# A change to a kernel

A Trainium2 kernel in raw Bass. Each change is traced through the code before it is run; then its result is given, and at the end why.

## The inputs

From the reference program:

~~~python
D_MODEL = 2048
BATCH = 1
SEQ = 256
DEPTH = 1
DEC_BATCH = 8
DEC_SEQ = 8
PAST_LEN = 2048
PAGE_SIZE = 128
MIX = D_MODEL
HEAD_DIM = 64
ATT_WIDTH = MIX // 2
N_HEADS = ATT_WIDTH // HEAD_DIM
SSM_WIDTH = MIX // 4
SSM_GROUP = 16
N_SSM_GROUPS = SSM_WIDTH // SSM_GROUP
SSM_STATE = 64
CONV_CH = MIX // 4
CONV_K = 3
ATT_PATTERNS = ((128, 1), (512, 4), (2048, 16))
ATT_SPAN = 128
ATT_BLOCK = 128
ATT_MAX_WINDOW = 2048
D_FF = -(-8 * D_MODEL // (3 * 256)) * 256
IN_COLS = 3 * ATT_WIDTH + SSM_WIDTH + 3 * CONV_CH
SPLITS = (ATT_WIDTH, 2 * ATT_WIDTH, 3 * ATT_WIDTH, 3 * ATT_WIDTH + SSM_WIDTH,
          3 * ATT_WIDTH + SSM_WIDTH + CONV_CH, 3 * ATT_WIDTH + SSM_WIDTH + 2 * CONV_CH)
DT_MIN = 0.001
DT_MAX = 0.1
RMS_EPS = 1e-6
NEG = -1e30
kernel_name = 'hymba_s5_shortconv_dilated_swa_step'
~~~

The reference program's inputs, by name, type and shape:

~~~text
x_prompt: float32 [1, 256, 2048]
x_sample: float32 [8, 8, 2048]
cache_kv: float32 [1, 8, 2048, 2, 16, 64]
state_conv: float32 [1, 8, 2, 512]
state_ssm_re: float32 [1, 8, 32, 64]
state_ssm_im: float32 [1, 8, 32, 64]
g_mix_norm: float32 [1, 2048]
w_in: float32 [1, 2048, 5120]
ssm_a_re: float32 [1, 32, 64]
ssm_a_im: float32 [1, 32, 64]
ssm_log_dt: float32 [1, 32]
ssm_b_re: float32 [1, 32, 64, 16]
ssm_b_im: float32 [1, 32, 64, 16]
ssm_c_re: float32 [1, 32, 16, 64]
ssm_c_im: float32 [1, 32, 16, 64]
ssm_d: float32 [1, 32, 16]
ssm_w_glu: float32 [1, 512, 512]
ssm_b_glu: float32 [1, 512]
conv_w: float32 [1, 3, 512]
g_out: float32 [1, 2048]
w_out: float32 [1, 2048, 2048]
g_ffn_norm: float32 [1, 2048]
w_gate: float32 [1, 2048, 5632]
w_up: float32 [1, 2048, 5632]
w_down: float32 [1, 5632, 2048]
g_final: float32 [2048]
~~~

## The kernel

This version passes the check below. Parts that the changes do not touch are left out, as marked.

~~~python
import math
from contextlib import ExitStack
import concourse.bass as bass
import numpy as np
from concourse import mybir
ALU = mybir.AluOpType
ACT = mybir.ActivationFunctionType
AX = mybir.AxisListType
F32 = mybir.dt.float32
F32R = mybir.dt.float32r
I32 = mybir.dt.int32
ds = bass.ds
P = 128
D_MODEL, SEQ, DEC_BATCH, DEC_SEQ, PAST_LEN = 2048, 256, 8, 8, 2048
NT = SEQ + DEC_BATCH * DEC_SEQ
KT = D_MODEL // P
N_HEADS, HEAD_DIM = 16, 64
ATT_WIDTH = N_HEADS * HEAD_DIM
SSM_WIDTH = CONV_CH = 512
SSM_GROUP, SSM_STATE = 16, 64
N_GROUPS = SSM_WIDTH // SSM_GROUP
ST = N_GROUPS * SSM_STATE // P
# ... lines 23 to 27 left out
NEG = -1e30
SCALE = HEAD_DIM ** -0.5
PATTERNS = ((128, 1), (512, 4), (2048, 16))
ZQ, ZK, ZV, ZU, ZH, ZGB, ZGC = 0, 8, 16, 24, 28, 32, 36
NF = 8
NC = 4
SL = SEQ + DEC_BATCH * (DEC_SEQ + 1)
# ... lines 35 to 45 stand in the diff
N_IN = IN_COLS // 512 * U_IN
N_OUT = D_MODEL // 512 * U_IN
N_GU = 2 * D_FF // 512 * U_IN
# ... lines 49 to 56 left out
def constants():
    t = np.arange(P) % DEC_SEQ
    past = log_mask(multiplicity(PAST_LEN + t[:, None] - cache_positions()[None, :]))
    new = np.full((P, 2 * DEC_BATCH - 1, DEC_SEQ), NEG, np.float32)
    new[:, DEC_BATCH - 1] = log_mask(multiplicity(t[:, None] - np.arange(DEC_SEQ)[None, :]))
    q = np.arange(P)[:, None]
    first = log_mask(multiplicity(q - np.arange(P)[None, :]))
    second = log_mask(multiplicity(q + P - np.arange(2 * P)[None, :]))
    keep = np.ones((P, SL), np.float32)
# ... lines 66 to 70 left out
C_PROMPT = C_NEW + (2 * DEC_BATCH - 1) * DEC_SEQ
C_KEEP = C_PROMPT + 3 * P
C_END = C_KEEP + SL
# ... lines 74 to 78 left out
        self.eng, self.sem, self.done, self.it, self.per = eng, sem, 0, None, 0
    def value(self):
        return self.done if self.it is None else self.it * self.per + self.done
    def __call__(self, ins, wait=True):
# ... lines 83 to 86 left out
    def enter(self, it, per):
        self.it, self.per, self.start = it, per, self.done
# ... lines 89 to 91 left out
        self.it = None
def build(nc, a, o):
    with ExitStack() as ctx:
        base = (nc.sbuf_base + 63) // 64 * 64
        top = [base]
        def at(name, shape, dt=F32, offset=None):
            return nc.alloc_sbuf_tensor_at(name, shape, dt, offset=base + offset)
# ... lines 99 to 101 left out
            def take(self, name, shape, dt=F32):
                t = at(name, shape, dt, self.pos)
                self.pos += (4 * int(np.prod(shape[1:])) + 31) // 32 * 32
                assert self.pos <= self.end, (name, self.pos, self.end)
                return t
# ... lines 107 to 110 left out
        ZEND = H0 + ZT * NT * 4
        assert base + END <= nc.sbuf_usable_end
        keep = Region(0, X0)
# ... lines 114 to 119 stand in the diff
        halo = keep.take("halo", [P, NC, 2 * DEC_BATCH])
        x1 = at("x1", [P, KT, NT], F32, X0)
        xh = at("xh", [P, KT, NT], F32R, XN0)
# ... lines 123 to 129 left out
        hh = at("hh", [P, FT, NT], F32R, H0)
        hl = at("hl", [P, FT, NT], F32R, H0 + FT * NT * 4)
        hm = at("hm", [P, FT, NT], F32, H0 + FT * NT * 4)
# ... lines 133 to 154 stand in the diff
        h0 = low.take("h0", [P, 2, ST, DEC_BATCH])
# ... lines 156 to 168 stand in the diff
        dec = low.take("dec", [P, 2, SL])
        xr = low.take("xr", [P, 2, SL])
# ... lines 171 to 177 stand in the diff
        bmat = early.take("bmat", [P, 2, ST, 32])
        btmp = early.take("btmp", [P, 4, ST, 32])
        late = Region(SSM0, H0)
        wglu = late.take("wglu", [P, NC, SSM_WIDTH])
        ysig = late.take("ysig", [P, NC, NT])
        ps = ctx.enter_context(nc.psum_tensor("ps", [P, 8, 512], F32))
# ... lines 184 to 199 stand in the diff
                 "out": (a["w_out"], N_IN, 2, U_IN, 5),
                 "gu": (a["w_gu"], N_IN + N_OUT, D_FF // 512, U_IN, 7),
                 "dn": (a["w_dn"], N_IN + N_OUT + N_GU, 2, U_DOWN, 18)}
        PAIRS = 20
        NORMS = [(0, KT, V_MIX), (0, 8, V_OUT), (8, 4, V_OUT + 8), (12, 4, V_OUT + 12), (0, KT, V_FFN), (0, KT, V_FIN)]
        def tiles_before(k):
            return sum(n for _, n, _ in NORMS[:k])
        def norm_source(k, i, n=1):
            if k in (0, 4, 5):
                return x1[:, i:i + n, :]
            first = {1: ZQ, 2: ZU, 3: ZH}[k]
            return z[:, first + i:first + i + n, :]
        score_turn = {}
        for r in range(2):
            for key in [("s", r, g) for g in range(3)] + [("p", r, e) for e in range(2)]:
# ... lines 215 to 221 stand in the diff
        def turn_bank(*key):
            return 2 + turn[key] % 2
        block = ctx.enter_context(nc.Block())
        @block.sync
        def _(sy):
            def weights(which):
                src, first, pairs, units, _ = GEMMS[which]
# ... lines 229 to 234 left out
            for c in range(4):
                sy.dma_start(x1[:, 4 * c:4 * c + 4, :], a["xt"][:, 4 * c:4 * c + 4, :]).then_inc(S["x_in"], 16)
                sy.wait_ge(S["x_in"], 16 * (c + 1))
            sy.dma_start(ident[:], a["consts"][:, 0:P]).then_inc(S["const_in"], 16)
            sy.dma_start(halo[:], a["halo"]).then_inc(S["const_in"], 16)
# ... lines 240 to 252 stand in the diff
            sy.wait_ge(S["unit_done"], SPL + N_IN)
            sy.dma_start(bmat[:], a["ssm_b"]).then_inc(S["ssm_in"], 16)
            sy.dma_start(cmat[:], a["ssm_c"]).then_inc(S["ssm_in"], 16)
# ... lines 256 to 261 left out
            sy.dma_start(o["conv"][:, :, 0:2], cu[:, :, SEQ:SEQ + 2]).then_inc(S["conv_stored"], 16)
            for c in range(NC):
                sy.dma_start(o["conv"][:, c, 2:18].rearrange("p (b j) -> p b j", j=2),
# ... lines 265 to 277 stand in the diff
            sy.wait_ge(S["y_acc"], NC + START)
            sy.dma_start(wglu[:], a["w_glu"]).then_inc(S["glu_in"], 16)
            sy.dma_start(o["state"], ho[:]).then_inc(S["glu_in"], 16)
# ... lines 281 to 292 left out
        def _(act):
# ... lines 294 to 331 left out
            act.wait_ge(S["sin_ready"], 2)
            act.activation(par[:, 14:16, :], par[:, 12:14, :], ACT.Sin).then_inc(S["sin_done"], 1)
            for c in range(6):
# ... lines 335 to 354 stand in the diff
                            lo, hi = (0, P) if t == 0 else (P, 3 * P)
                            act.activation(sp[:, e, lo:hi], sp[:, e, lo:hi], ACT.Exp, bias=pmax[:, 1, 2 * e + t:2 * e + t + 1],
                                           scale=SCALE, accum_out=pmax[:, 2, 2 * e + t:2 * e + t + 1]).then_inc(S["pp_exp"], 1)
                    for g in range(3):
# ... lines 359 to 363 left out
                        act.activation(ptk[:, 4 * g:4 * g + w, :].rearrange("p a n -> p (a n)"), ps[:, b, 0:w * P], ACT.Copy) \
                            .then_inc(S["pt_moved"], 1)
                        if g == 2:
# ... lines 367 to 374 stand in the diff
            act.wait_ge(S["y_acc"], NC + START)
            for c in range(NC):
# ... lines 377 to 419 left out
        def _(dve):
# ... lines 421 to 458 left out
            step = Steps(dve, S["par_step"])
            are, aim, ldt = (vec[:, c:c + ST] for c in (V_ARE, V_AIM, V_DT))
            def arr(i):
                return par[:, i, :]
# ... lines 463 to 489 left out
            v.tensor_scalar(arr(12), arr(4), 3.1415925, -3.1415925, ALU.min, ALU.max).then_inc(S["sin_ready"], 1)
# ... lines 491 to 493 left out
            v.tensor_scalar(arr(13), arr(5), -1.0, math.pi / 2, ALU.mult, ALU.add).then_inc(S["sin_ready"], 1)
            dve.wait_ge(S["sin_done"], 1)
            SIN, COS = 14, 15
            step(v.tensor_tensor(arr(5), arr(COS), arr(COS), ALU.mult))
            step(v.tensor_tensor(arr(6), arr(SIN), arr(SIN), ALU.mult))
# ... lines 499 to 505 stand in the diff
            step(v.tensor_tensor(arr(3), are, are, ALU.mult))
            step(v.tensor_tensor(arr(4), aim, aim, ALU.mult))
            step(v.tensor_tensor(arr(3), arr(3), arr(4), ALU.add))
# ... lines 509 to 524 left out
            v.tensor_tensor(bmat[:, 0], btmp[:, 0], btmp[:, 1], ALU.subtract).then_inc(S["bt_ready"], 1)
            v.tensor_tensor(bmat[:, 1], btmp[:, 2], btmp[:, 3], ALU.add).then_inc(S["bt_ready"], 1)
# ... lines 527 to 546 left out
            for c in range(NC):
                last = v.tensor_tensor(zs(ZH)[:, c], zs(ZGB)[:, c], cas[:, c, :, 0:DEC_SEQ], ALU.mult)
# ... lines 549 to 551 left out
            dve.wait_ge(S["bt_done"], 2)
            for i in range(2):
                v.tensor_copy(bt[:, i].rearrange("p c n -> p (c n)"), ps[:, 6 + i, :]).then_inc(S["bt_moved"], 1)
# ... lines 555 to 561 stand in the diff
                    dve.wait_ge(S["tab_ready"], it * 4 + (i + 1))
                    dve.wait_ge(S["x_proj"], it * 4 + (i + 1))
                    xre, xim = ps[:, 6, 0:SL], ps[:, 7, 0:SL]
# ... lines 565 to 567 left out
                    v.tensor_tensor(tm[:, 3], xre, s_, ALU.mult).then_inc(S["x_rot"], 1)
# ... lines 569 to 580 left out
                    step(v.tensor_tensor(hb[:, b, 0], tm[:, 0], tm[:, 1], ALU.subtract))
                    v.tensor_tensor(hb[:, b, 1], tm[:, 2], tm[:, 3], ALU.add).then_inc(S["ssm_h"], 1)
                    dve.wait_ge(S["ssm_h"], it * 4 + (i + 1) + START)
# ... lines 584 to 603 stand in the diff
                            dve.wait_ge(S["ppt_done"], it * 4 + 2 * r + START)
                        v.tensor_tensor(sp[:, e], ps[:, score_bank("p", r, e), 0:3 * P], const[:, C_PROMPT - P:C_PROMPT + 2 * P], ALU.add) \
                            .then_inc(S["ps_masked"], 1)
                        dve.wait_ge(S["ps_masked"], it * 4 + (2 * r + e + 1) + START)
                        step(v.tensor_reduce(pmax[:, 0, 2 * e:2 * e + 1], sp[:, e, 0:P], AX.X, ALU.max), wait=False)
# ... lines 609 to 617 stand in the diff
                        step(v.tensor_scalar(sp[:, e, 0:P], sp[:, e, 0:P], pmax[:, 3, 2 * e:2 * e + 1], None, ALU.mult), wait=False)
# ... lines 619 to 628 stand in the diff
                step(v.scalar_tensor_tensor(out=yb[:, 0:SEQ], in0=us[:, 0:SEQ], scalar=dcol[:], in1=ps[:, 5, 0:SEQ],
                                            op0=ALU.mult, op1=ALU.add), wait=False)
                tail = lambda x: x.rearrange("p (b s) -> p b s", s=STEP1)[:, :, 1:]
# ... lines 632 to 647 left out
            def x_out(which, it, g):
                _, first, _, units, _ = GEMMS[which]
# ... lines 650 to 692 left out
            norm(5)
        @block.gpsimd
# ... lines 695 to 716 stand in the diff
                    pool.wait_ge(S["po_done"], it * 4 + 2 * r + START)
                    apart()
                    for dst, t in ((qs, ZQ), (ks, ZK)):
                        step(g_.tensor_copy(dst[:].rearrange("p (a n) -> p a n", a=1), z[:, ds(it * 2 + (t + r), 1), 0:SEQ]), wait=False)
# ... lines 721 to 758 stand in the diff
                step(g_.tensor_copy(us[:, 0:SEQ], ub[:, 0:SEQ]), wait=False)
                step(g_.tensor_copy(us[:, SEQ:SL].rearrange("p (b s) -> p b s", s=STEP1)[:, :, 1:],
# ... lines 761 to 772 left out
        def _(pe):
            t_ = nc.tensor
# ... lines 775 to 781 stand in the diff
            def sum_squares(k):
                for c in range(NORMS[k][1] // 4):
# ... lines 784 to 788 left out
            def product(which, ah, al, ready):
                _, first, pairs, units, before = GEMMS[which]
                with pe.Fori(0, pairs) as it:
                    for g in range(2):
                        pe.wait_ge(FREE[g], it + (before + 1))
                        for j in range(units):
                            pe.wait_ge(S["w_lo"], it * (2 * units) + (RAW + first + g * units + j + 1))
                            slot = (g * units + j) % SPL
                            for kk in range(2):
# ... lines 798 to 800 left out
                                for n in range(4):
# ... lines 802 to 805 left out
                                    last = t_.matmul(out, wlo[:, slot, w], ah[:, k, :], start=False, stop=(k == 2 * units - 1))
# ... lines 807 to 813 left out
            for c in range(6):
                cols = slice(P * (c // 2), P * (c // 2) + P) if c < 4 else slice(SEQ, NT)
                for i in range(4):
                    f = 4 * (c % 2) + i
                    last = t_.transpose(ps[0:(P if c < 4 else 64), c, P * i:P * i + P], z[:, ZV + f, cols], ident[:])
                last.then_inc(S["vpt_done"], 1)
            pe.wait_ge(S["bt_ready"], 2)
            for i in range(2):
                for c in range(NC):
                    last = t_.transpose(ps[:, 6 + i, P * c:P * c + P], bmat[:, i, 4 * c:4 * c + 4, :].rearrange("p s n -> p (s n)"), ident[:])
# ... lines 824 to 830 stand in the diff
                    if n < 0:
                        pe.wait_ge(S["ps_masked"], it * 4 + START)
# ... lines 833 to 839 stand in the diff
                    n = turn[key] - 2
                    if n < 0:
# ... lines 842 to 876 stand in the diff
                        score_free(("p", r, e))
                        b, h = score_bank("p", r, e), slice(64 * e, 64 * e + 64)
# ... lines 879 to 907 stand in the diff
                        b = turn_bank("pp", r, e)
# ... lines 909 to 921 stand in the diff
                        pe.wait_ge(S["ssm_static"], it + 1)
                    pe.wait_ge(S["x_rot"], it * 4 + i + START)
# ... lines 924 to 926 left out
                def read_out(i):
                    pe.wait_ge(S["ssm_h"], it * 4 + (i + 1) + START)
                    if i == 0:
                        pe.wait_ge(S["y_acc"], it + START)
                    q = slice(32 * i, 32 * i + 32)
# ... lines 932 to 950 stand in the diff
            pe.wait_ge(S["y_glu"], NC)
            for n in range(NC):
                for k in range(NC):
                    last = t_.matmul(ps[:, n, 0:NT], wglu[:, k, P * n:P * n + P], z[:, ZU + k, :], start=(k == 0), stop=(k == NC - 1))
# ... lines 955 to 976 left out
def kernel(x_prompt, x_sample, cache_kv, state_conv, state_ssm_re, state_ssm_im, g_mix_norm, w_in, ssm_a_re, ssm_a_im,
# ... lines 978 to 981 left out
    arr = np.asarray
    ins = {}
# ... lines 984 to 991 stand in the diff
    gate, up = pack_weights(arr(w_gate)[0]), pack_weights(arr(w_up)[0])
    ins["w_gu"] = np.stack([x.reshape(-1, U_IN, P, UNIT) for x in (gate, up)], axis=1).reshape(-1, P, UNIT)
    ins["w_dn"] = pack_weights(arr(w_down)[0])
    col = lambda x: arr(x).reshape(-1, P).T
# ... lines 996 to 1032 left out
~~~

## The check

Each version is built for the chip and then run in the instruction-level simulator with its race detector on. The run must end, and the outputs must be finite and agree with the reference within bounds. A version can fail by a data race, a semaphore race, a deadlock, NaN or inf, wrong values, a read of memory that it has not written, or a refusal by the build. The simulator fills memory that was never written with NaN and refuses most reads of bytes that still belong to an earlier tile.

## Change 1, to the kernel above

~~~diff
--- before.py
+++ after.py
@@ -35,11 +35,14 @@
 STEP1 = DEC_SEQ + 1
 CL = (SEQ + 2) + DEC_BATCH * (DEC_SEQ + 2)
 START = 1
-ONE_AHEAD = """ps_masked ppt_moved po_moved x_rot y_acc sq_done
+ONE_AHEAD = """ps_masked ppt_moved po_moved x_rot y_acc o_scaled
 o_done po_done c_done pt_done ppt_done ssm_h""".split()
 KEYS_OLD = 768
 KEY_TILES = (KEYS_OLD + 512) // P
 NKEYS = KEY_TILES * P + DEC_BATCH * DEC_SEQ
+KU = 2 * P
+KN = KEY_TILES * P // KU
+TB = 16
 UNIT = 1024
 RAW, SPL = 4, 2
 U_IN, U_DOWN = D_MODEL // 256, D_FF // 256
@@ -114,6 +117,7 @@
         ident = keep.take("ident", [P, P])
         ones = keep.take("ones", [P, P])
         vec = keep.take("vec", [P, V_END])
+        ptmp = at("ptmp", [P, 2, SEQ], F32, keep.pos)
         rstd = keep.take("rstd", [P, NT])
         rtmp = keep.take("rtmp", [P, NT])
         var = keep.take("var", [P, NT])
@@ -133,22 +137,23 @@
         z = at("z", [P, ZT, NT], F32, H0)
         upper = Region(ZEND, END)
         vt = upper.take("vt", [P, KEY_TILES, ATT_WIDTH])
-        kt = upper.take("kt", [P, 4, NF * P])
+        kt = upper.take("kt", [P, 2, NF, KU])
         bt = upper.take("bt", [P, 2, NC, P])
         sq = at("sq", [P, 2, 4, NT], F32, ZEND)
         deadv = Region(H0 + ZV * NT * 4, H0 + ZU * NT * 4)
         ptk = deadv.take("ptk", [P, KEY_TILES + 1, P])
-        qbd = deadv.take("qbd", [P, DEC_BATCH, NF, 2 * DEC_SEQ])
         deadg = Region(H0 + ZGB * NT * 4, ZEND)
         sp = deadg.take("sp", [P, 2, 3 * P])
-        ptp = deadg.take("ptp", [P, 3 * P])
         qs = deadg.take("qs", [P, SEQ])
         ks = deadg.take("ks", [P, SEQ])
         vs = deadg.take("vs", [P, 2, P])
         low = Region(XN0, H0)
         const = low.take("const", [P, C_END - P])
-        sall = low.take("sall", [P, 2, NKEYS])
-        sk = low.take("sk", [P, 2, 4 * P])
+        sall = low.take("sall", [P, NKEYS])
+        qst = low.take("qst", [P, 2, NF, 32])
+        osb = low.take("osb", [P, 2 * P])
+        base1 = low.take("base1", [P, 2, ST, TB])
+        base16 = low.take("base16", [P, 2, ST, TB + 1])
         vp = low.take("vp", [P, 2, ATT_WIDTH])
         vn = low.take("vn", [P, ATT_WIDTH])
         cmat = low.take("cmat", [P, 2, ST, 32])
@@ -156,13 +161,14 @@
         ho = low.take("ho", [P, 2, ST, STEP1])
         par = low.take("par", [P, 30, ST])
         pari = low.take("pari", [P, 2, ST], I32)
-        smax = low.take("smax", [P, 4, 2])
+        smax = low.take("smax", [P, 6])
         pmax = low.take("pmax", [P, 4, 4])
         us = low.take("us", [P, SL])
         bs = low.take("bs", [P, 2, P])
         cs = low.take("cs", [P, 2, 4, 32])
+        ptp = low.take("ptp", [P, 2, 3 * P])
         dcol = low.take("dcol", [P, 1])
-        magc = low.take("magc", [P, 1])
+        magc = low.take("magc", [P, 2])
         SSM0 = low.pos
         tabc = low.take("tabc", [P, 2, SL])
         tabs = low.take("tabs", [P, 2, SL])
@@ -171,7 +177,6 @@
         gr = low.take("gr", [P, 2, SL])
         tm = low.take("tm", [P, 4, SL])
         hb = low.take("hb", [P, 2, 2, SL])
-        ptmp = low.take("ptmp", [P, 4, P])
         early = Region(SSM0, H0)
         cu = early.take("cu", [P, NC, CL])
         ca = early.take("ca", [P, NC, CL])
@@ -184,16 +189,16 @@
         names = """x_in const_in vec_in ssm_in glu_in kv_stored conv_stored stored
         ones_set sq_ready sq_used var_ready root_ready rstd_step rstd_ready m_ready m_hi m_lo
         w_hi w_lo unit_done free0 free1 h_hi h_lo y_ready y_step
-        vpt_done vp_moved conv_done statics_zero par_step par_exp bt_ready bt_done bt_moved
-        sin_ready sin_done qbd_ready pool_step dve_step
-        k_used v_used sk_moved sq_done s_masked s_max p_exp p_norm pt_done pt_moved o_done o_moved
+        vpt_done vp_moved conv_done par_step turn_ready bt_ready bt_done bt_moved
+        sin_ready sin_done q_zero q_ready pool_step dve_step
+        k_used v_used s_masked s_max p_exp pt_done pt_moved o_done o_scaled o_turned o_moved
         q_static ps_done ps_masked ps_max pp_exp pp_norm ppt_done ppt_moved po_done po_moved
         ssm_static tab_ready x_proj x_rot ssm_h c_done y_acc y_glu glu_done glu_sig mixed_done""".split()
-        names += [f"raw_in{i}" for i in range(RAW)] + [f"k_in{i}" for i in range(4)]
+        names += [f"raw_in{i}" for i in range(RAW)] + [f"k_in{i}" for i in range(2)]
         names += [f"v_in{i}" for i in range(KEY_TILES)]
         S = {n: ctx.enter_context(nc.semaphore(n)) for n in names}
         RAW_IN = [S[f"raw_in{i}"] for i in range(RAW)]
-        K_IN = [S[f"k_in{i}"] for i in range(4)]
+        K_IN = [S[f"k_in{i}"] for i in range(2)]
         V_IN = [S[f"v_in{i}"] for i in range(KEY_TILES)]
         FREE = [S["free0"], S["free1"]]
         GEMMS = {"in": (a["w_in"], 0, IN_COLS // 1024, U_IN, 0),
@@ -215,7 +220,7 @@
                 score_turn[key] = len(score_turn)
         turn = {}
         for r in range(2):
-            for key in [("sq", r, g) for g in range(3)] + [("pt", r, g) for g in range(3)] + [("pp", r, e) for e in range(2)]:
+            for key in [("pt", r, g) for g in range(3)] + [("pp", r, e) for e in range(2)]:
                 turn[key] = len(turn)
         def score_bank(*key):
             return score_turn[key] % 2
@@ -240,13 +245,13 @@
             weights("in")
             def load_k(n, j):
                 sy.wait_ge(S["k_used"], n + (j + 1))
-                sy.dma_start(kt[:, j % 4, :], a["ck"][ds(n + j, 1), :, :].rearrange("a p n -> p (a n)")).then_inc(K_IN[j % 4], 16)
+                sy.dma_start(kt[:, j % 2], a["ck"][ds(n + j, 1), :, :].rearrange("a p (f k) -> p (a f) k", f=NF)).then_inc(K_IN[j % 2], 16)
             def load_v(n, j):
                 sy.wait_ge(S["v_used"], n + (j + 1))
                 slot = j % KEY_TILES
                 sy.dma_start(vt[:, slot, :], a["cv"][ds(n + j, 1), :, :].rearrange("a p n -> p (a n)")).then_inc(V_IN[slot], 16)
             sy.wait_ge(S["sq_used"], KT)
-            for j in range(4):
+            for j in range(2):
                 load_k(0, j)
             for j in range(KEY_TILES):
                 load_v(0, j)
@@ -265,13 +270,12 @@
                              cu[:, c, SEQ + 2:CL].rearrange("p (b s) -> p b s", s=DEC_SEQ + 2)[:, :, DEC_SEQ:]) \
                     .then_inc(S["conv_stored"], 16)
             def cache(it, last):
-                n = it * (2 * KEY_TILES)
                 for r in range(2):
-                    for j in range(KEY_TILES * r + 4, KEY_TILES * (r + 1) + (0 if last and r else 4)):
-                        load_k(n, j)
+                    for j in range(KN * r + 2, KN * (r + 1) + (0 if last and r else 2)):
+                        load_k(it * (2 * KN), j)
                     if not (last and r):
                         for j in range(KEY_TILES * (r + 1), KEY_TILES * (r + 2)):
-                            load_v(n, j)
+                            load_v(it * (2 * KEY_TILES), j)
             with sy.Fori(0, NC - 1) as it:
                 cache(it, False)
             cache(NC - 1, True)
@@ -335,20 +339,19 @@
                 act.wait_ge(S["vpt_done"], c + 1)
                 dst = vp[:, c // 2, 512 * (c % 2):512 * (c % 2) + 512] if c < 4 else vn[0:64, 512 * (c - 4):512 * (c - 3)]
                 act.activation(dst, ps[0:(P if c < 4 else 64), c, :], ACT.Copy).then_inc(S["vp_moved"], 1)
+            act.wait_ge(S["q_zero"], 1)
+            def queries(it, r):
+                act.wait_ge(S["k_used"], it * (2 * KN) + (2 if r == 0 else 2 + KN))
+                for e in range(2):
+                    h = slice(64 * e, 64 * e + 64)
+                    for i in range(2):
+                        act.activation(qst[h, r, i:NF:2, 16 * i + 8 * e:16 * i + 8 * e + 8],
+                                       z[h, ZQ + i:ZQ + NF:2, ds(it * 16 + (SEQ + 8 * r), 8)], ACT.Copy).then_inc(S["q_ready"], 1)
             with act.Fori(0, NC) as it:
                 for r in range(2):
-                    for g in range(3):
-                        k = 3 * r + g
-                        w = 512 if g < 2 else 256
-                        act.wait_ge(S["k_used"], it * (2 * KEY_TILES) + (4 + KEY_TILES * r + min(4 * (g + 1), KEY_TILES)))
-                        act.wait_ge(S["sq_done"], it * 6 + max(k - 1, 0) + START)
-                        b = score_bank("s", r, g)
-                        act.activation(sk[:, k % 2, 0:w], ps[:, b, 0:w], ACT.Copy).then_inc(S["sk_moved"], 1)
-                        if g == 2:
-                            act.activation(sk[0:64, k % 2, 256:384], ps[0:64, b, 256:384], ACT.Copy).then_inc(S["sk_moved"], 1)
+                    queries(it, r)
                     act.wait_ge(S["s_max"], it * 2 + (r + 1))
-                    act.activation(sall[:, r], sall[:, r], ACT.Exp, bias=smax[:, 1, r:r + 1], scale=SCALE,
-                                   accum_out=smax[:, 2, r:r + 1]).then_inc(S["p_exp"], 1)
+                    act.activation(sall[:], sall[:], ACT.Exp, bias=smax[:, 3:4], scale=SCALE, accum_out=smax[:, 4:5]).then_inc(S["p_exp"], 1)
                     for e in range(2):
                         for t in range(2):
                             act.wait_ge(S["ps_max"], it * 4 + (2 * r + e + 1))
@@ -367,8 +370,8 @@
                             act.activation(ptk[0:64, KEY_TILES, :], ps[0:64, b, 256:384], ACT.Copy).then_inc(S["pt_moved"], 1)
                     for e in range(2):
                         act.wait_ge(S["ppt_done"], it * 4 + (2 * r + e + 1) + START)
-                        act.wait_ge(S["po_done"], it * 4 + (2 * r + e) + START)
-                        act.activation(ptp[:], ps[:, turn_bank("pp", r, e), 0:3 * P], ACT.Copy).then_inc(S["ppt_moved"], 1)
+                        act.wait_ge(S["po_done"], it * 4 + (2 * r) + START)
+                        act.activation(ptp[:, e], ps[:, turn_bank("pp", r, e), 0:3 * P], ACT.Copy).then_inc(S["ppt_moved"], 1)
                     act.wait_ge(S["po_done"], it * 4 + (2 * r + 2) + START)
                     act.activation(z[:, ds(it * 2 + r, 1), 0:SEQ].rearrange("p a n -> p (a n)"), ps[:, 4, 0:SEQ], ACT.Copy) \
                         .then_inc(S["po_moved"], 1)
@@ -499,7 +502,8 @@
             step(v.tensor_tensor(arr(5), arr(5), arr(6), ALU.add))
             step(v.tensor_scalar(arr(5), arr(5), -0.5, 1.5, ALU.mult, ALU.add))
             step(v.tensor_tensor(arr(COS), arr(COS), arr(5), ALU.mult))
-            step(v.tensor_tensor(arr(SIN), arr(SIN), arr(5), ALU.mult))
+            v.tensor_tensor(arr(SIN), arr(SIN), arr(5), ALU.mult).then_inc(S["turn_ready"], 1)
+            dve.wait_ge(S["turn_ready"], 1)
             step(v.tensor_tensor(arr(7), arr(MAG), arr(COS), ALU.mult))
             step(v.tensor_scalar(arr(7), arr(7), -1.0, None, ALU.add))
             step(v.tensor_tensor(arr(8), arr(MAG), arr(SIN), ALU.mult))
@@ -555,7 +559,7 @@
             dve.wait_ge(S["conv_stored"], 16 * (1 + NC))
             with dve.Fori(0, NC) as it:
                 step = Steps(dve, S["dve_step"])
-                step.enter(it, 75)
+                step.enter(it, 79)
                 def scan(i):
                     b = i % 2
                     c_, s_ = tabc[:, b, :], tabs[:, b, :]
@@ -584,20 +588,24 @@
                     step(v.tensor_copy(ho[:, :, ds(it * 4 + i, 1), :],
                                        hb[:, b, :, SEQ - 1:SL:STEP1].rearrange("p a (c k) -> p a c k", c=1)))
                 for r in range(2):
-                    dve.wait_ge(S["pt_done"], it * 6 + START)
+                    dve.wait_ge(S["pt_done"], it * 6 + 3 * r + START)
                     for g in range(3):
-                        dve.wait_ge(S["sq_done"], it * 6 + (3 * r + g + 1) + START)
-                        b = turn_bank("sq", r, g)
+                        dve.wait_ge(S["k_used"], it * (2 * KN) + (2 + KN * r + min(2 * (g + 1), KN)))
+                        b = score_bank("s", r, g)
                         w = 512 if g < 2 else 256
                         c0 = C_PAST - P + 512 * g
-                        v.tensor_tensor(sall[:, r, 512 * g:512 * g + w], ps[:, b, 0:w], const[:, c0:c0 + w], ALU.add) \
+                        v.tensor_tensor(sall[:, 512 * g:512 * g + w], ps[:, b, 0:w], const[:, c0:c0 + w], ALU.add) \
                             .then_inc(S["s_masked"], 1)
+                        if g == 1:
+                            dve.wait_ge(S["s_masked"], it * 8 + (4 * r + 2))
+                            step(v.tensor_reduce(smax[:, 0:1], sall[:, 0:1024], AX.X, ALU.max), wait=False)
                     new = C_NEW - P + 8 * (DEC_BATCH - 1 - r)
-                    v.tensor_tensor(sall[:, r, KEY_TILES * P:NKEYS], ps[:, b, 256:320], const[:, ds(it * -16 + new, 64)], ALU.add) \
+                    v.tensor_tensor(sall[:, KEY_TILES * P:NKEYS], ps[:, b, 256:320], const[:, ds(it * -16 + new, 64)], ALU.add) \
                         .then_inc(S["s_masked"], 1)
                     dve.wait_ge(S["s_masked"], it * 8 + (4 * r + 4))
-                    step(v.tensor_reduce(smax[:, 0, r:r + 1], sall[:, r], AX.X, ALU.max))
-                    v.tensor_scalar(smax[:, 1, r:r + 1], smax[:, 0, r:r + 1], -SCALE, None, ALU.mult).then_inc(S["s_max"], 1)
+                    step(v.tensor_reduce(smax[:, 1:2], sall[:, 1024:NKEYS], AX.X, ALU.max))
+                    step(v.tensor_tensor(smax[:, 2:3], smax[:, 0:1], smax[:, 1:2], ALU.max))
+                    v.tensor_scalar(smax[:, 3:4], smax[:, 2:3], -SCALE, None, ALU.mult).then_inc(S["s_max"], 1)
                     for e in range(2):
                         dve.wait_ge(S["ps_done"], it * 4 + (2 * r + e + 1))
                         if e == 0:
@@ -609,9 +617,6 @@
                         step(v.tensor_reduce(pmax[:, 0, 2 * e + 1:2 * e + 2], sp[:, e, P:3 * P], AX.X, ALU.max))
                         v.tensor_scalar(pmax[:, 1, 2 * e:2 * e + 2], pmax[:, 0, 2 * e:2 * e + 2], -SCALE, None, ALU.mult) \
                             .then_inc(S["ps_max"], 1)
-                    dve.wait_ge(S["p_exp"], it * 2 + (r + 1))
-                    step(v.reciprocal(smax[:, 3, r:r + 1], smax[:, 2, r:r + 1]))
-                    v.tensor_scalar(sall[:, r], sall[:, r], smax[:, 3, r:r + 1], None, ALU.mult).then_inc(S["p_norm"], 1)
                     dve.wait_ge(S["pp_exp"], it * 8 + (4 * r + 4))
                     step(v.reciprocal(pmax[:, 3, :], pmax[:, 2, :]))
                     for e in range(2):
@@ -619,10 +624,16 @@
                         v.tensor_scalar(sp[:, e, P:3 * P], sp[:, e, P:3 * P], pmax[:, 3, 2 * e + 1:2 * e + 2], None, ALU.mult) \
                             .then_inc(S["pp_norm"], 1)
                     scan(2 * r)
+                    dve.wait_ge(S["p_exp"], it * 2 + (r + 1))
+                    step(v.reciprocal(smax[:, 5:6], smax[:, 4:5]))
                     dve.wait_ge(S["o_done"], it * 2 + (r + 1) + START)
+                    v.tensor_scalar(osb[:], ps[:, 4, 0:2 * P], smax[:, 5:6], None, ALU.mult).then_inc(S["o_scaled"], 1)
+                    dve.wait_ge(S["o_turned"], it * 2 + (r + 1))
                     for e in range(2):
-                        src = ps[64 * e:64 * e + 64, 4, 0:P].rearrange("p (f n) -> p f n", f=NF)[:, :, 8 * e:8 * e + 8]
-                        v.tensor_copy(z[64 * e:64 * e + 64, 0:NF, ds(it * 16 + (SEQ + 8 * r), 8)], src).then_inc(S["o_moved"], 1)
+                        for i in range(2):
+                            src = ps[64 * e:64 * e + 64, 4, 2 * P + P * i:3 * P + P * i].rearrange("p (c n) -> p c n", n=32)
+                            v.tensor_copy(z[64 * e:64 * e + 64, i:NF:2, ds(it * 16 + (SEQ + 8 * r), 8)],
+                                          src[:, :, 16 * i + 8 * e:16 * i + 8 * e + 8]).then_inc(S["o_moved"], 1)
                     scan(2 * r + 1)
                 dve.wait_ge(S["c_done"], it * 4 + 4 + START)
                 yb = z[:, ds(it + ZU, 1), :].rearrange("p a n -> p (a n)")
@@ -695,22 +706,47 @@
         def _(pool):
             g_ = nc.gpsimd
             step = Steps(pool, S["pool_step"])
+            pool.wait_ge(S["turn_ready"], 1)
+            g_.memset(qst[:], 0.0).then_inc(S["q_zero"], 1)
+            def powers(c_, s_):
+                k = 1
+                while k < TB:
+                    ck_, sk_ = (x[:, :, k - 1:k].to_broadcast([P, ST, k]) for x in (c_, s_))
+                    q = [ptmp[:, j // 2, P * (j % 2):P * (j % 2) + ST * k].rearrange("p (s n) -> p s n", n=k) for j in range(4)]
+                    step(g_.tensor_tensor(q[0], c_[:, :, 0:k], ck_, ALU.mult), wait=False)
+                    step(g_.tensor_tensor(q[1], s_[:, :, 0:k], sk_, ALU.mult), wait=False)
+                    step(g_.tensor_tensor(q[2], c_[:, :, 0:k], sk_, ALU.mult), wait=False)
+                    step(g_.tensor_tensor(q[3], s_[:, :, 0:k], ck_, ALU.mult))
+                    step(g_.tensor_tensor(c_[:, :, k:2 * k], q[0], q[1], ALU.subtract), wait=False)
+                    step(g_.tensor_tensor(s_[:, :, k:2 * k], q[2], q[3], ALU.add))
+                    k *= 2
+                q0, q1 = (ptmp[:, j, :].rearrange("p (s n) -> p s n", n=TB) for j in range(2))
+                step(g_.tensor_tensor(q0, c_, c_, ALU.mult), wait=False)
+                step(g_.tensor_tensor(q1, s_, s_, ALU.mult))
+                step(g_.tensor_tensor(q0, q0, q1, ALU.add))
+                step(g_.tensor_scalar(q0, q0, -0.5, 1.5, ALU.mult, ALU.add))
+                step(g_.tensor_tensor(c_, c_, q0, ALU.mult), wait=False)
+                step(g_.tensor_tensor(s_, s_, q0, ALU.mult))
+            for j in range(2):
+                step(g_.tensor_copy(base1[:, j, :, 0:1], par[:, 15 - j, :].rearrange("p (s n) -> p s n", n=1)))
+            powers(base1[:, 0], base1[:, 1])
+            step(g_.tensor_copy(base16[:, :, :, 1:2], base1[:, :, :, TB - 1:TB]), wait=False)
+            for j, one in ((0, 1.0), (1, 0.0)):
+                step(g_.memset(base16[:, j, :, 0:1], one))
+            powers(base16[:, 0, :, 1:], base16[:, 1, :, 1:])
+            step(g_.memset(us[:], 0.0))
+            pool.wait_ge(S["bt_moved"], 2)
             pool.wait_ge(S["vp_moved"], 6)
             pool.wait_ge(S["kv_stored"], 16)
-            step(g_.memset(qbd[:], 0.0))
-            for e in range(2):
-                for b in range(DEC_BATCH):
-                    g_.tensor_copy(qbd[64 * e:64 * e + 64, b, :, 8 * e:8 * e + 8],
-                                   z[64 * e:64 * e + 64, ZQ:ZQ + NF, SEQ + 8 * b:SEQ + 8 * b + 8]).then_inc(S["qbd_ready"], 1)
-                pool.wait_ge(S["qbd_ready"], DEC_BATCH * (e + 1))
-            step(g_.memset(us[:], 0.0))
-            pool.wait_ge(S["bt_moved"], 2)
             pool.wait_ge(S["conv_stored"], 16 * (1 + NC))
+            for x, one in ((tabc, 1.0), (tabs, 0.0)):
+                for b in range(2):
+                    step(g_.memset(x[:, b, SEQ:SL].rearrange("p (b s) -> p b s", s=STEP1)[:, :, 0:1], one))
             before = step.done
             with pool.Fori(0, NC) as it:
                 step = Steps(pool, S["pool_step"])
                 step.done = before
-                step.enter(it, 252)
+                step.enter(it, 44)
                 def apart():
                     pool.wait_ge(S["kv_stored"], 16)
                 def heads(r):
@@ -721,38 +757,23 @@
                     g_.tensor_copy(vs[:], vp[:, :, ds(it * (2 * P) + r * P, P)]).then_inc(S["q_static"], 1)
                 def table(i):
                     b = i % 2
+                    c_, s_ = tabc[:, b, :], tabs[:, b, :]
+                    tile = ds(it * 4 + i, 1)
+                    step(g_.tensor_copy(magc[:, b:b + 1], par[:, 1, tile]))
                     pool.wait_ge(S["ssm_h"], it * 4 + max(i - 1, 0) + START)
-                    apart()
-                    c_, s_ = tabc[:, b, :], tabs[:, b, :]
-                    column = lambda k: par[:, k, ds(it * 4 + i, 1)]
-                    step(g_.tensor_copy(c_[:, 0:1], column(15)), wait=False)
-                    step(g_.tensor_copy(s_[:, 0:1], column(14)), wait=False)
-                    step(g_.tensor_copy(magc[:], column(1)))
-                    k = 1
-                    while k < SEQ:
-                        ck_, sk_ = (x[:, k - 1:k].to_broadcast([P, k]) for x in (c_, s_))
-                        step(g_.tensor_tensor(ptmp[:, 0, 0:k], c_[:, 0:k], ck_, ALU.mult), wait=False)
-                        step(g_.tensor_tensor(ptmp[:, 1, 0:k], s_[:, 0:k], sk_, ALU.mult), wait=False)
-                        step(g_.tensor_tensor(ptmp[:, 2, 0:k], c_[:, 0:k], sk_, ALU.mult), wait=False)
-                        step(g_.tensor_tensor(ptmp[:, 3, 0:k], s_[:, 0:k], ck_, ALU.mult))
-                        step(g_.tensor_tensor(c_[:, k:2 * k], ptmp[:, 0, 0:k], ptmp[:, 1, 0:k], ALU.subtract), wait=False)
-                        step(g_.tensor_tensor(s_[:, k:2 * k], ptmp[:, 2, 0:k], ptmp[:, 3, 0:k], ALU.add))
-                        k *= 2
-                    q0, q1 = (ptmp[:, 2 * j:2 * j + 2, :].rearrange("p a n -> p (a n)") for j in range(2))
-                    step(g_.tensor_tensor(q0, c_[:, 0:SEQ], c_[:, 0:SEQ], ALU.mult), wait=False)
-                    step(g_.tensor_tensor(q1, s_[:, 0:SEQ], s_[:, 0:SEQ], ALU.mult))
-                    step(g_.tensor_tensor(q0, q0, q1, ALU.add))
-                    step(g_.tensor_tensor(dec[:, b, :], const[:, C_KEEP - P:C_END - P], magc[:].to_broadcast([P, SL]), ALU.mult), wait=False)
-                    step(g_.tensor_scalar(q0, q0, -0.5, 1.5, ALU.mult, ALU.add))
-                    for x, one in ((c_, 1.0), (s_, 0.0)):
+                    step(g_.tensor_tensor(dec[:, b, :], const[:, C_KEEP - P:C_END - P], magc[:, b:b + 1].to_broadcast([P, SL]), ALU.mult), wait=False)
+                    near = [base1[:, j, tile, :].to_broadcast([P, TB, TB]) for j in range(2)]
+                    far = [base16[:, j, tile, 0:TB].rearrange("p c (a b) -> p (c a) b", b=1).to_broadcast([P, TB, TB]) for j in range(2)]
+                    cq, sq_, q0, q1 = (x.rearrange("p (a b) -> p a b", b=TB) for x in (c_[:, 0:SEQ], s_[:, 0:SEQ], ptmp[:, 0], ptmp[:, 1]))
+                    step(g_.tensor_tensor(cq, far[0], near[0], ALU.mult), wait=False)
+                    step(g_.tensor_tensor(sq_, far[1], near[0], ALU.mult), wait=False)
+                    step(g_.tensor_tensor(q0, far[1], near[1], ALU.mult), wait=False)
+                    step(g_.tensor_tensor(q1, far[0], near[1], ALU.mult), wait=False)
+                    for j, x in enumerate((c_, s_)):
                         slots = x[:, SEQ:SL].rearrange("p (b s) -> p b s", s=STEP1)
-                        first, scale = (y[:, 0:DEC_SEQ].rearrange("p (a s) -> p a s", a=1).to_broadcast([P, DEC_BATCH, DEC_SEQ])
-                                        for y in (x, q0))
-                        step(g_.tensor_tensor(slots[:, :, 1:], first, scale, ALU.mult), wait=False)
-                        step(g_.memset(slots[:, :, 0:1], one), wait=one == 0.0)
-                    step(g_.tensor_tensor(c_[:, 0:SEQ], c_[:, 0:SEQ], q0, ALU.mult), wait=False)
-                    last = g_.tensor_tensor(s_[:, 0:SEQ], s_[:, 0:SEQ], q0, ALU.mult)
-                    last.then_inc(S["tab_ready"], 1)
+                        step(g_.tensor_copy(slots[:, :, 1:], base1[:, j, tile, 0:DEC_SEQ].to_broadcast([P, DEC_BATCH, DEC_SEQ])), wait=j == 1)
+                    step(g_.tensor_tensor(cq, cq, q0, ALU.subtract), wait=False)
+                    g_.tensor_tensor(sq_, sq_, q1, ALU.add).then_inc(S["tab_ready"], 1)
                 pool.wait_ge(S["y_acc"], it + START)
                 apart()
                 ub = z[:, ds(it + ZU, 1), :].rearrange("p a n -> p (a n)")
@@ -775,7 +796,7 @@
             pe.sem_inc(S["unit_done"], SPL)
             pe.sem_inc(S["free0"], 1)
             pe.sem_inc(S["free1"], 1)
-            pe.sem_inc(S["k_used"], 4)
+            pe.sem_inc(S["k_used"], 2)
             pe.sem_inc(S["v_used"], KEY_TILES)
             for name in ONE_AHEAD:
                 pe.sem_inc(S[name], START)
@@ -824,7 +845,6 @@
                 last.then_inc(S["bt_done"], 1)
             pe.wait_ge(S["bt_moved"], 2)
             pe.wait_ge(S["vp_moved"], 6)
-            pe.wait_ge(S["qbd_ready"], 2 * DEC_BATCH)
             with pe.Fori(0, NC) as it:
                 def score_free(key):
                     n = score_turn[key] - 2
@@ -833,7 +853,7 @@
                         return
                     kind, r, g = next(k for k, m in score_turn.items() if m == n)
                     if kind == "s":
-                        pe.wait_ge(S["sk_moved"], it * 8 + (4 * r + (g + 1 if g < 2 else 4)))
+                        pe.wait_ge(S["s_masked"], it * 8 + (4 * r + (g + 1 if g < 2 else 4)))
                     else:
                         pe.wait_ge(S["ps_masked"], it * 4 + (2 * r + g + 1) + START)
                 def turn_free(key):
@@ -842,35 +862,27 @@
                         pe.wait_ge(S["ppt_moved"], it * 4 + START)
                         return
                     kind, r, g = next(k for k, m in turn.items() if m == n)
-                    if kind == "sq":
-                        pe.wait_ge(S["s_masked"], it * 8 + (4 * r + (g + 1 if g < 2 else 4)))
-                    elif kind == "pt":
+                    if kind == "pt":
                         pe.wait_ge(S["pt_moved"], it * 8 + (4 * r + (g + 1 if g < 2 else 4)))
                     else:
                         pe.wait_ge(S["ppt_moved"], it * 4 + (2 * r + g + 1) + START)
                 def scores(r, g):
                     score_free(("s", r, g))
                     b = score_bank("s", r, g)
-                    q = lambda f: qbd[:, ds(it * 2 + r, 1), f, :].rearrange("p a n -> p (a n)")
-                    for j in range(4 * g, min(4 * g + 4, KEY_TILES)):
-                        n = KEY_TILES * r + j
-                        pe.wait_ge(K_IN[n % 4], it * (16 * 2 * KEY_TILES // 4) + 16 * (n // 4 + 1))
-                        for f in range(NF):
-                            col = P * (j - 4 * g) + 16 * f
-                            last = t_.matmul(ps[:, b, col:col + 16], kt[:, n % 4, P * f:P * f + P], q(f), start=True, stop=True)
-                        last.then_inc(S["k_used"], 1)
-                        if j == KEY_TILES - 2:
-                            for f in range(NF):
-                                t_.matmul(ps[0:64, b, 256 + 16 * f:272 + 16 * f], z[:, ZK + f, SEQ:NT], q(f), start=True, stop=True)
-                def turn_scores(r, g):
-                    turn_free(("sq", r, g))
-                    b, k = turn_bank("sq", r, g), (3 * r + g) % 2
-                    pe.wait_ge(S["sk_moved"], it * 8 + (4 * r + (g + 1 if g < 2 else 4)))
-                    for i in range(4 if g < 2 else 2):
-                        last = t_.transpose(ps[:, b, P * i:P * i + P], sk[:, k, P * i:P * i + P], ident[:])
+                    if g == 0:
+                        pe.wait_ge(S["q_ready"], it * 8 + 4 * (r + 1))
+                    def heads(cols, keys):
+                        for i in range(2):
+                            for c in range(4):
+                                last = t_.matmul(ps[32 * c:32 * c + 32, b, cols], qst[:, r, 2 * c + i, :], keys(2 * c + i),
+                                                 start=(i == 0), stop=(i == 1), tile_position=(0, 32 * c))
+                        return last
                     if g == 2:
-                        last = t_.transpose(ps[:, b, 256:320], sk[0:64, k, 256:384], ident[0:64, 0:64])
-                    last.then_inc(S["sq_done"], 1)
+                        heads(slice(KU, KU + NT - SEQ), lambda f: z[:, ZK + f, SEQ:NT])
+                    for u in range(2 * g, min(2 * g + 2, KN)):
+                        n = KN * r + u
+                        pe.wait_ge(K_IN[n % 2], it * (16 * KN) + 16 * (n // 2 + 1))
+                        heads(slice(KU * (u - 2 * g), KU * (u - 2 * g) + KU), lambda f: kt[:, n % 2, f, :]).then_inc(S["k_used"], 1)
                 def prompt_scores(r):
                     pe.wait_ge(S["q_static"], it * 2 + (r + 1))
                     for e in range(2):
@@ -879,29 +891,33 @@
                         t_.matmul(ps[:, b, 0:P], qs[h, 0:P], ks[h, 0:P], start=True, stop=True)
                         t_.matmul(ps[:, b, P:3 * P], qs[h, P:2 * P], ks[h, :], start=True, stop=True).then_inc(S["ps_done"], 1)
                 def probabilities(r):
-                    pe.wait_ge(S["p_norm"], it * 2 + (r + 1))
+                    pe.wait_ge(S["p_exp"], it * 2 + (r + 1))
                     for g in range(3):
                         turn_free(("pt", r, g))
                         b = turn_bank("pt", r, g)
                         for i in range(4 if g < 2 else 2):
                             n = 4 * g + i
-                            last = t_.transpose(ps[:, b, P * i:P * i + P], sall[:, r, P * n:P * n + P], ident[:])
+                            last = t_.transpose(ps[:, b, P * i:P * i + P], sall[:, P * n:P * n + P], ident[:])
                         if g == 2:
-                            last = t_.transpose(ps[0:64, b, 256:384], sall[:, r, KEY_TILES * P:NKEYS], ident[:])
+                            last = t_.transpose(ps[0:64, b, 256:384], sall[:, KEY_TILES * P:NKEYS], ident[:])
                         last.then_inc(S["pt_done"], 1)
                     pe.wait_ge(S["po_moved"], it * 2 + r + START)
                     for j in range(KEY_TILES + 1):
                         pe.wait_ge(S["pt_moved"], it * 8 + (4 * r + (j // 4 + 1 if j < KEY_TILES else 4)))
                         if j < KEY_TILES:
                             pe.wait_ge(V_IN[j], it * 32 + 16 * (r + 1))
-                        for f in range(NF):
-                            w = slice(P * f, P * f + P)
-                            lhs, rhs = (vt[:, j, w], ptk[:, j, 16 * f:16 * f + 16]) if j < KEY_TILES else \
-                                (vn[0:64, w], ptk[0:64, j, 16 * f:16 * f + 16])
-                            last = t_.matmul(ps[:, 4, 16 * f:16 * f + 16], lhs, rhs, start=(j == 0 and f == 0),
-                                             stop=(j == KEY_TILES), skip_group_check=True)
+                        for c in range(4):
+                            rows, w = slice(0, P if j < KEY_TILES else 64), slice(2 * P * c, 2 * P * c + 2 * P)
+                            vals = vt[:, j, w] if j < KEY_TILES else vn[0:64, w]
+                            last = t_.matmul(ps[32 * c:32 * c + 32, 4, 0:2 * P], ptk[rows, j, 32 * c:32 * c + 32], vals,
+                                             start=(j == 0), stop=(j == KEY_TILES), tile_position=(0, 32 * c))
                         last.then_inc(S["v_used"] if j < KEY_TILES else S["o_done"], 1)
-                def prompt_probabilities(r):
+                def turn_output(r):
+                    pe.wait_ge(S["o_scaled"], it * 2 + (r + 1) + START)
+                    for i in range(2):
+                        last = t_.transpose(ps[:, 4, 2 * P + P * i:3 * P + P * i], osb[:, P * i:P * i + P], ident[:])
+                    last.then_inc(S["o_turned"], 1)
+                def turn_prompt(r):
                     for e in range(2):
                         pe.wait_ge(S["pp_norm"], it * 4 + (2 * r + e + 1))
                         turn_free(("pp", r, e))
@@ -909,13 +925,13 @@
                         for i in range(3):
                             last = t_.transpose(ps[:, b, P * i:P * i + P], sp[:, e, P * i:P * i + P], ident[:])
                         last.then_inc(S["ppt_done"], 1)
-                        if e == 0:
-                            pe.wait_ge(S["o_moved"], it * 4 + (2 * r + 2))
+                def prompt_output(r):
+                    for e in range(2):
                         pe.wait_ge(S["ppt_moved"], it * 4 + (2 * r + e + 1) + START)
                         h = slice(64 * e, 64 * e + 64)
-                        t_.matmul(ps[h, 4, 0:P], vs[:, 0, h], ptp[:, 0:P], start=True, stop=True)
-                        t_.matmul(ps[h, 4, P:SEQ], vs[:, 0, h], ptp[:, P:SEQ], start=True, stop=False)
-                        t_.matmul(ps[h, 4, P:SEQ], vs[:, 1, h], ptp[:, SEQ:3 * P], start=False, stop=True) \
+                        t_.matmul(ps[h, 4, 0:P], vs[:, 0, h], ptp[:, e, 0:P], start=True, stop=True)
+                        t_.matmul(ps[h, 4, P:SEQ], vs[:, 0, h], ptp[:, e, P:SEQ], start=True, stop=False)
+                        t_.matmul(ps[h, 4, P:SEQ], vs[:, 1, h], ptp[:, e, SEQ:3 * P], start=False, stop=True) \
                             .then_inc(S["po_done"], 1)
                 def project(i):
                     if i == 0:
@@ -932,19 +948,17 @@
                     t_.matmul(ps[q, 5, 0:SL], cs[:, 0, i, :], hb[:, i % 2, 0], start=True, stop=False)
                     t_.matmul(ps[q, 5, 0:SL], cs[:, 1, i, :], hb[:, i % 2, 1], start=False, stop=True).then_inc(S["c_done"], 1)
                 for r in range(2):
+                    for g in range(3):
+                        scores(r, g)
+                    prompt_scores(r)
                     project(2 * r)
-                    scores(r, 0)
-                    scores(r, 1)
-                    turn_scores(r, 0)
-                    scores(r, 2)
-                    turn_scores(r, 1)
-                    turn_scores(r, 2)
                     if r:
                         read_out(1)
-                    prompt_scores(r)
                     probabilities(r)
+                    turn_prompt(r)
                     project(2 * r + 1)
-                    prompt_probabilities(r)
+                    turn_output(r)
+                    prompt_output(r)
                     read_out(2 * r)
                 read_out(3)
             pe.wait_ge(S["glu_in"], 32)
@@ -984,8 +998,8 @@
     ins["xt"] = np.concatenate([features(arr(x_prompt)[0]), features(arr(x_sample).reshape(-1, D_MODEL))], axis=2)
     pos = cache_positions()
     kv = arr(cache_kv)[0]
-    ck = kv[:, pos, 0].reshape(DEC_BATCH, KEY_TILES, P, NF, P)
-    ins["ck"] = ck.transpose(0, 1, 4, 3, 2).reshape(-1, P, NF * P)
+    ck = kv[:, pos, 0].reshape(DEC_BATCH, KN, KU, NF, P)
+    ins["ck"] = ck.transpose(0, 1, 4, 3, 2).reshape(-1, P, NF * KU)
     ins["cv"] = kv[:, pos, 1].reshape(-1, P, ATT_WIDTH)
     ins["w_in"] = pack_weights(arr(w_in)[0])
     ins["w_out"] = pack_weights(arr(w_out)[0])
~~~

### Trace

1. The hunks, in diff order.
- Constants: KU=256, KN=5, TB=16; `o_scaled` replaces `sq_done` in ONE_AHEAD.
- SBUF: `ptmp` [P,2,256] laid at `keep.pos` over rstd/rtmp; `kt` two slots; `qbd`, `sk` gone; `sall` single; `qst`, `osb`, `base1`, `base16` new; `ptp` doubled in low; `smax` six columns; `magc` two.
- Semaphores: q_zero, q_ready, o_scaled, o_turned, turn_ready added; K_IN two.
- Sync: K loads in units of 256 keys.
- Scalar: `queries`; exp on `sall`; `ptp[:, e]`.
- Vector: 79 steps, split maximum, scaling on the output, `osb`, copies out of bank 4 columns 256:512.
- Pool: rotation tables from two power tables, 44 steps.
- PE: column-tiled scores and values, `turn_output`, `turn_prompt`, `prompt_output`, new order.
- Host: `ck` repacked.

2. Does low still fit? Before SSM0, 10752+4096=14848 bytes leave and 5376+2048+1024+2048+2176+3072=15744 arrive, so SSM0 moves up 896. `ptmp` (2048) leaves the end, a net fall of 1152. From SSM0, low holds 5·2624+5248+5248=23616; early holds 5408+5408+4096+8192=23104. Both lie inside the earlier end. `kt` stays at 16384 bytes.

3. Step counts. Vector: each r adds the early reduce and the `ALU.max` combine, 2·2=4, so 75+4=79. Pool: the old table had 3+48+5+4+1=61 steps, 244 in four, plus 4 in `heads`, leaving 4 of 252 elsewhere. The new table has 1+1+4+2+1=9, so 36+4+4=44. Both agree.

4. K ring. `k_used` starts at 2 and `load_k` waits for `n + (j + 1)`, so unit j needs unit j-2 consumed. Each slot gets five loads per trip: PE waits `it * (16 * KN) + 16 * (n // 2 + 1)`; trip 1, n=0 wants 96, which is 80+16. The last call stops at j=9. Balanced.

5. Scores. `qst[:, r, 2 * c + i, :]` is [128,32], nonzero only at columns 16i+8e, and i=1 accumulates onto i=0 in quadrant c. Zeros from the other parity leave each row right. Row 32c+16i+8e+t keeps t = row mod 8 for the mask. A second `start` in the bank clears bits, but that half's earlier group is closed. In g=2 the new keys go to 256:320 before unit 4, so the unit's `k_used` covers them. Vector waits 2+{2,4,5}+5r+10it.

6. Could `qst` be rewritten while PE reads it? `queries` waits for k_used 10it+2 (r=0) or 10it+7, after all earlier units; `q_ready` gives 4 per r against `it * 8 + 4 * (r + 1)`. Zeroing precedes through `q_zero`.

7. Single `sall`: Vector now waits `pt_done ... it * 6 + 3 * r + START`, the transposes of the previous r, themselves after the exp. `smax[:,0]` and `[:,1]` are both covered by the step wait before the combine. `smax[:,5]` is written by a waited step before `osb`.

8. The removed `qbd_ready` wait also carried `kv_stored`, needed before `ptk` overwrites V. Is that lost? `prompt_scores(r)` waits for `q_static`, which Pool issues after its own `kv_stored` wait, and it comes before `probabilities`, whose transposes feed `ptk`. The order holds.

9. Tables. base1[b]=(b+1)θ, base16[a]=16aθ; `far`·`near` gives (16a+b+1)θ, with cos = cc−ss and sin = sc+cs, as coded. Slot-zero columns are set once and never overwritten. `powers` uses at most 16·8=128 columns per quarter of `ptmp`. The wait at j==1 covers q0, q1, cq and sq_ before the final pair. `ptmp` shares bytes with rstd/rtmp; the first use follows turn_ready, after the first norm on Vector as far as `par` lying in the low region shows. The norm body is left out.

10. Deadlock? PE runs scores, prompt_scores, project(2r), read_out(1) at r=1, probabilities, turn_prompt, project(2r+1), turn_output. Vector's `scan(0)` needs project(0), and `o_done` comes before project(1), which needs only scan(0)'s x_rot. `scan(1)` follows o_moved and project(1). read_out stays in the order 0,1,2,3. No cycle shows in the printed lines.

11. Banks 2 and 3: turn now has 10 keys, each freed by the key two before; the pp at key 3 follows pt at 1, and trip wrap waits `ppt_moved` for the whole trip. `ptp[:, e]` waits for `po_done` at 4it+2r+START, both earlier e.

12. Bank 4 holds three things: the sample output in 0:256, its transpose in 256:512, and the prompt output in 0:256. Vector's scaling read is closed by `pe.wait_ge(S["o_scaled"], ...)`. Vector's next access is the copy out of `ps[64 * e:64 * e + 64, 4, 2 * P + P * i:3 * P + P * i]`, four instructions after `o_turned`. The old PE code waited `o_moved` before the prompt matmuls; that wait is removed. What else orders them?

13. Following it at it=0, r=0: PE issues the transposes (o_turned=1), then `prompt_output(0)`, whose only wait before its first matmul is `ppt_moved` ≥ 1+START. Scalar raises that after `ppt_done`, from `turn_prompt`, and `po_done` ≥ START, already met. Neither depends on o_moved. PE therefore writes `ps[h, 4, 0:P]` on partitions 0–63 while Vector reads columns 256:512 of the same bank and partitions. Columns are disjoint, so values are not overwritten, but the Trainium skill's PSUM page says two engines on one bank and quadrant collide whatever columns they touch. The same holds at r=1 and every trip. Scalar's `po_moved` read of bank 4 is likewise unordered against these copies.

14. Could timing keep them apart? `ppt_moved` is normally complete by then, since turn_prompt precedes project(2r+1) and the wait for o_scaled, so PE goes straight from transposes into matmuls just as Vector wakes. No semaphore separates them.

15. The remaining value path: `osb` is freed by o_turned; the transposed row 16i+8e at partitions 64e goes to feature 2c+i, which is right. The counts, layouts and arithmetic hold. The main fault found is the bank-4 overlap of PE writes with Vector reads, met in the first trip. Its bytes do not overlap, so a detector looking only at bytes would pass it; with bank conflicts counted, the forecast is a data race.

Verdict before the run: it fails with a data race (chance of passing: 35 in 100).

### Result

The version failed with a data race.

~~~text
PsumBankConflict: PSUM bank conflict (core 0): DVE READ(ps) and the earlier PE WRITE(ps) both use PSUM bank 4, partitions 0-31, and nothing orders them: the earlier instruction is PE instruction #2090 and engine DVE is only synchronized with PE instructions through #2087.
Prior Instruction I-5013 :  PE Matmult out=[dt.float32@ps_set+2176:[[4096, 64], [1, 128]]] in=[dt.float32@ptp_96_set+256:[[768, 128], [1, 128]], dt.float32@vs_77_set+128:[[256, 128], [1, 64]]] start_tensor_calc=False stop_tensor_calc=True tile_size=(128, 64) tile_position=(0, 0)  update:S[po_done]++1
Current Instruction I-2943 : DVE TensorCopy out=[dt.float32@z_68_set:R[DVE_tmp_2950][[12800, 64], [640, 4], [1, 8]]] in=[dt.float32@ps_set+2304:[[4096, 64], [32, 4], [1, 8]]]  update:S[o_moved]++1
~~~

## Trying a fix

Steps 12 to 14 found it. I-5013, the matmul raising `po_done`, writes bank 4 from `ptp`; I-2943, the copy raising `o_moved`, reads it. The message's #2090 against #2087 shows that DVE's `o_turned` wait does not cover that matmul. PE needs the removed wait back, recounted for four copies per r.

~~~diff
--- before.py
+++ after.py
@@ -927,4 +927,5 @@
                         last.then_inc(S["ppt_done"], 1)
                 def prompt_output(r):
+                    pe.wait_ge(S["o_moved"], it * 8 + 4 * (r + 1))
                     for e in range(2):
                         pe.wait_ge(S["ppt_moved"], it * 4 + (2 * r + e + 1) + START)
~~~

Four copies per r raise `o_moved`, eight per trip, so the wait holds back the prompt matmuls until all have read bank 4; Scalar's later read is ordered through `po_done`. The copies need only `turn_output` and earlier PE work, so no cycle appears. A left-out wait may still use the old total of 16 for `o_moved`, now 32, and the unprinted norm lines could hide a race over `ptmp`. Passing is more likely than not. Chance of passing: 75 in 100.

The patched version passed the check.

The patched version passed, not run on a chip. The wait cures the fault: all four copies of a given r precede the prompt matmuls, whose overlap with them is given up. The forecast's "need only `turn_output` and earlier PE work" is false: the copies also follow `p_exp` from Scalar and, through `scan(2 * r)`, `tab_ready` from Pool. Its remarks on left-out `o_moved` and norm lines were guesses; no fault showed there.

## Why change 1 failed

The deciding rule is in the message and the Trainium skill's PSUM page: two engines in one bank and quadrant collide even on disjoint columns. Before the change, `pe.wait_ge(S["o_moved"], it * 4 + (2 * r + 2))` kept the prompt matmuls behind the copies. That page measured PE writes against VectorE reads, with an error status and mostly wrong data for the colliding reads, so the same is to be expected on a chip whenever the two overlap in time (not run).

The trace in hindsight. The trace's forecast was right. Steps 12 and 13 decided it, and both hold. The recounts agree: 79 and 44 steps, a net fall of 1152 bytes, 96 on the K ring.

The result settles that bank conflicts count even where bytes do not overlap, step 15's open doubt. Step 14's timing was a guess, and step 9's `ptmp` overlay leaned on the norm body, which is left out. Step 13's second conflict, Scalar's `po_moved` read against the copies, was not named by the message. In the patched version it is closed as well: that read waits for `po_done`, which now follows the copies.

To carry over. When a change puts a new result in free columns of a PSUM bank already in use, or drops a wait around such a bank, check that semaphores order every two accesses by different engines to that bank and 32-partition quadrant, directly or through other waits, however disjoint the columns.
